# A change to a kernel

A Trainium2 kernel in raw Bass. Each change is traced through the code before it is run; then its result is given, and at the end why.

## The inputs

From the reference program:

~~~python
D_MODEL = 1024
BATCH = 1
SEQ = 512
DEPTH = 1
HEAD_DIM = 64
ATTN_HEADS = 8
ATTN_W = ATTN_HEADS * HEAD_DIM
CONV_W = 256
MEM_HEADS = 4
MEM_W = MEM_HEADS * HEAD_DIM
MIX_W = ATTN_W + CONV_W + MEM_W
N_MEM = 256
DILATED_PATTERNS = ((128, 1), (512, 4), (2048, 16))
ROPE_THETA = 500000.0
ROT_DIM = HEAD_DIM // 4
CONV_K = 31
FFN_CONV_K = 3
D_FF = 2816
IN_COLS = 3 * ATTN_W + 2 * CONV_W + MEM_W
SPLITS = (ATTN_W, 2 * ATTN_W, 3 * ATTN_W, 3 * ATTN_W + 2 * CONV_W)
NORM_EPS = 1e-6
NEG_INF = -1e30
DEPTH_2 = 2
FOX_HEADS = 8
NSA_HEADS = 8
NSA_KV_HEADS = 2
NSA_GROUP = NSA_HEADS // NSA_KV_HEADS
CMP_BLOCK = 32
CMP_STRIDE = 16
CMP_HIDDEN = 4 * HEAD_DIM
SEL_BLOCK = 64
SEL_TOPK = 16
WINDOW = 512
Q_BLOCK = 128
ROPE_DIM = HEAD_DIM // 4
D_FF_2 = 4 * D_MODEL
RMS_EPS = 1e-6
FORGET_BIAS_INIT = 3.0
FORCE_SCORE = 1e6
NEG_BIG = -1e30
FOX_W = FOX_HEADS * HEAD_DIM
NSA_W = NSA_HEADS * HEAD_DIM
KV_W = NSA_KV_HEADS * HEAD_DIM
D_IN = sum(SPLITS_2)
def setup_inputs(seed=0):
    out = dict(first_inputs(seed))
    for name, value in second_inputs(seed + 1).items():
        if name != "x":
            out[name + "_2"] = value
    return out
def setup_inputs(seed=0):
    import zlib
    import numpy as np
    out = dict(_drawn_inputs(seed))
    spreads = {}
    factors = {'mix_norm_g': 6.98,
     'mem_norm_g': 8.0,
     'q_norm_g': 8.0,
     'k_norm_g': 8.0,
     'mq_norm_g': 8.0,
     'mk_norm_g': 8.0,
     'conv_dw_b': 4.167,
     'conv_ln_g': 6.126,
     'conv_ln_b': 7.287,
     'ffn_norm_g': 3.717,
     'ffn_dw_b': 3.722,
     'norm_mix_2': 7.44,
     'b_forget_2': 5.378,
     'cmp_pos_2': 8.0,
     'cmp_b1_2': 8.0,
     'cmp_b2_2': 8.0,
     'norm_mlp_2': 3.831,
     'norm_final_2': 2.867}
    for name, (base, spread) in spreads.items():
        noise = np.random.default_rng([zlib.crc32(name.encode()), seed]).standard_normal(out[name].shape)
        drawn = base * np.exp(spread * noise) if base else spread * noise
        out[name] = __import__('jax').numpy.asarray(drawn.astype(out[name].dtype))
    for name, factor in factors.items():
        out[name] = (out[name] * factor).astype(out[name].dtype)
    return out
~~~

## The kernel

This version passes the check below. Parts that the changes do not touch are left out, as marked.

~~~python
import numpy as np
import concourse.bass as bass
from concourse import mybir
from contextlib import ExitStack
P = 128
S = 512
D = 1024
DC = D // P
HD = 64
NMEM = 256
CONV_K, CONV_W = 31, 256
HALO = CONV_K // 2
FF1, FF2 = 2816, 4096
LAYERS = 2
CMP_LEN, CMP_STEP = 32, 16
NCMP = (S - CMP_LEN) // CMP_STEP + 1
EPS = 1e-6
BIG = 1e30
TT = S // P
RING = 3
SINES_AT = 7
B_IN1, B_OUT1, B_UP1, B_DOWN1 = 0, 22, 30, 74
DOWN1_BLOCKS = 3
B_L = B_DOWN1 + DC * DOWN1_BLOCKS
# ... lines 25 to 29 left out
LAYER_BLOCKS = UPDOWN + 64
NBLOCKS = B_L + LAYERS * LAYER_BLOCKS
_PAR = [("mix_g", 8), ("mem_g", 8), ("q_g", 1), ("k_g", 1), ("mq_g", 1), ("mk_g", 1), ("inv_freq", 1),
# ... lines 33 to 37 left out
             (f"w2_k{_l}", 2 * P), (f"w2_v{_l}", P)]
PAR, _at = {}, 0
for _n, _w in _PAR:
    PAR[_n] = (_at, _w)
    _at += _w
NPAR = _at
EARLY = PAR["ffn_g"][0]
def build(nc, xT, memT, positions, wstream, params, fconst, bconst, lncount, trig2, out):
    dt = mybir.dt
    f32, f32r, bf16 = dt.float32, dt.float32r, dt.bfloat16
    ALU, ACT, AX = mybir.AluOpType, mybir.ActivationFunctionType, mybir.AxisListType
    ctx = ExitStack()
    with ctx:
        KIB = 1024
        base = 16512
        def at(name, shape, dtype, offset):
            return nc.alloc_sbuf_tensor_at(name, [P, *shape], dtype, offset=base + offset)
        def sem(name):
            return ctx.enter_context(nc.semaphore(name))
# ... lines 57 to 62 left out
        R = 84 * KIB
        T = R + 88 * KIB
# ... lines 65 to 67 left out
        qm = at("qm", [2, S], f32, R + 32 * KIB)
        km = at("km", [2, NMEM], f32, R + 36 * KIB)
        vm = at("vm", [2, 256], f32, R + 40 * KIB)
        conv_in = at("conv_in", [2, S + 2 * HALO], f32, R + 42 * KIB)
        lnr = at("lnr", [TT], f32, R + 59 * KIB)
        lni = at("lni", [TT], f32, R + 59 * KIB + 64)
        sqc = at("sqc", [2, S], f32, R + 83 * KIB)
        lny = at("lny", [2, S], f32, R + 83 * KIB)
        sqm = at("sqm", [2, NMEM], f32, R + 83 * KIB)
        accm = at("accm", [NMEM], f32, R + 85 * KIB)
        conv_acc = at("conv_acc", [2, S], f32, R + 47 * KIB)
        lnc = at("lnc", [TT, S], f32, R + 67 * KIB)
        srow = at("srow", [4, S], f32, R + 51 * KIB)
# ... lines 81 to 126 left out
        rt = at("rt", [S], f32, T + 4 * KIB)
# ... lines 128 to 130 left out
        acc = t1
# ... lines 132 to 135 left out
        yout = at("yout", [DC, S], f32, 52 * KIB)
        Q = T + 16 * KIB
# ... lines 138 to 147 left out
        rs = at("rs", [S], f32, Q + 64 + 1024 + 512)
        csc = at("csc", [2, 32], f32, Q + 64 + 1024 + 512 + 2048)
        assert base + Q + 64 + 1024 + 512 + 2048 + 256 <= nc.sbuf_usable_end
        ident, rot, headmean, mean1024, mean256 = (fc[:, i * P:(i + 1) * P] for i in range(5))
# ... lines 152 to 155 left out
        headsel = bc[:, 5 * P + 4 * 248:].rearrange("p (h n) -> p h n", h=8)
        def pcol(name, i=0, n=1):
            a = PAR[name][0] + i
            return par[:, a:a + n]
        ps = [ctx.enter_context(nc.psum_tensor(f"bank{i}", [P, S], f32)) for i in range(8)]
        w_loaded = [sem(f"w_loaded{i}") for i in range(RING)]
        zero_set, w_rounded, w_split, blocks_done = sem("zero_set"), sem("w_rounded"), sem("w_split"), sem("blocks_done")
        x_loaded = [sem(f"x_loaded{n}") for n in range(4)]
        mem_loaded, par_loaded, mask_loaded, pos_loaded, lnc_loaded = (
            sem(n) for n in ("mem_loaded", "par_loaded", "mask_loaded", "pos_loaded", "lnc_loaded"))
        norm_sq, norm_sum, norm_rt, norm_hi, norm_lo = (
            sem(n) for n in ("norm_sq", "norm_sum", "norm_rt", "norm_hi", "norm_lo"))
        par_early, fc_loaded, norm_cols = sem("par_early"), sem("fc_loaded"), sem("norm_cols")
        norm_acc, norm_ri, norm_row = sem("norm_acc"), sem("norm_ri"), sem("norm_row")
        csc_kept, trig_scaled = sem("csc_kept"), sem("trig_scaled")
        rs_kept, rs_applied, rope_in, gated = sem("rs_kept"), sem("rs_applied"), sem("rope_in"), sem("gated")
        act_took, dve_took, dve_chain, act_chain = (
            sem(n) for n in ("act_took", "dve_took", "dve_chain", "act_chain"))
        qk_sq, qk_sum, qk_var, qk_rt, qk_ri, qk_wide, qk_row, qk_raw, qk_final, rope_sum = (
            sem(n) for n in ("qk_sq", "qk_sum", "qk_var", "qk_rt", "qk_ri", "qk_wide", "qk_row", "qk_raw", "qk_final",
                             "rope_sum"))
# ... lines 177 to 198 left out
        TAKER = {"q": "dve", "k": "dve", "qm": "act", "km": "act", "v": "act", "vm": "act", "ga": "dve",
# ... lines 200 to 202 left out
        def tile(kind, i, block, n, bank=None):
            who = TAKER[kind]
            taken[who] += 1
            tiles.append((kind, i, block, n, len(tiles) % 4 if bank is None else bank, who, taken[who]))
            return len(tiles) - 1
# ... lines 208 to 210 left out
        QK = {t: e for e, t in enumerate(t for t in IN1 if tiles[t][0] in ("q", "k", "qm", "km"))}
        ROPE = {t: n for n, t in enumerate(t for t in IN1 if tiles[t][0] in ("q", "k"))}
        TURNED = {t: n for n, t in enumerate(t for t in IN1 if tiles[t][0] in ("v", "vm"))}
        def tokens(t):
            return NMEM if tiles[t][0] in ("km", "vm") else S
# ... lines 216 to 221 left out
        V_SEQ = {4: 0, 5: 1, 0: 2, 1: 3, 2: 4, 3: 5}
        LIN = []
# ... lines 224 to 240 left out
        def idx_of_rope(t):
            return tiles[t][1] + (4 if tiles[t][0] == "kr" else 0)
        def filled(t):
            return tiles[t][2] + tiles[t][3]
        def took(t):
            return (act_took if tiles[t][5] == "act" else dve_took), tiles[t][6]
        def first_sq(c):
            return sq[:, 0, :] if c == 0 else sq[:, 1, :] if c == DC - 1 else ps[6 + c % 2][:, :]
        def mem_sq(c):
            return sqm[:, c % 2, :] if c in (0, DC - 1) else ps[(6, 4)[c % 2]][:, 0:NMEM]
        NORM_AFTER = {2: OUT1, 3: DN1, 4: LIN[0]["out"], 5: LIN[0]["down1"], 6: LIN[1]["out"], 7: LIN[1]["down1"]}
        SCALED = {}
        for t in IN1[0:4] + UP1 + [t for ph in LIN for t in ph["in"] if tiles[t][0] in ("gate", "kz", "cmp", "v")]:
            SCALED[t] = len(SCALED) + 1
        NORM_G = {0: "mix_g", 1: "mem_g", 2: "ffn_g", 3: "norm_mix0", 4: "norm_mlp0", 5: "norm_mix1",
                  6: "norm_mlp1", 7: "norm_final"}
        T_ORDER = (0, 2, 1, 3)
        U1 = ([("b1", 2 * p + r, t) for p in range(4) for t in range(TT) for r in range(2)]
              + [("mem", 2 * p + r, t) for p in range(2) for t in range(TT) for r in range(2)])
        UF = [("fox", 2 * p + r, t) for p in range(4) for t in T_ORDER for r in range(2)]
        UN = [(k, p + 4 * r, t) for p in range(4) for both in ((0, 3), (1, 2)) for k in ("sel", "win")
# ... lines 262 to 268 left out
        NU = len(units)
        def width(u):
            kind, _, t = units[u][:3]
            return S if kind == "b1" else NMEM if kind == "mem" else P * (t + 1)
        LIN_OF = {FIRST["fox", l]: l for l in range(LAYERS)}
        GATED = ("sel", "win")
        def col_of(u):
            return (u + 16) % 64
        def s_bank(u):
            first = (2, 7, 0, 1) if units[u][3:] == (0,) else (0, 1, 2, 7)
            return ps[first[u % 4]]
        def in_place(u):
            return units[u][0] in GATED
        def exponentials(u):
            return s_bank(u)[:, 0:width(u)] if in_place(u) else prow[:, u % 4, 0:width(u)]
        def output(u):
            kind, h, t = units[u][:3]
            cols_ = slice(t * P, (t + 1) * P)
            if kind in ("b1", "mem"):
                c = h // 2 + (6 if kind == "mem" else 0)
                return mix_hi[:, c, cols_], mix_lo[:, c, cols_]
            if kind == "fox":
                return ya_hi[:, h // 2, cols_], ya_lo[:, h // 2, cols_]
            raise AssertionError(kind)
        def group_output(u):
            _, h, t = units[u][:3]
            t2 = units[u + 2][2]
            return [y[:, h % 4, :].rearrange("p (t n) -> p t n", n=P)[:, t:t2 + 1:t2 - t, :] for y in (yn_hi, yn_lo)]
        def outputs_before(u):
            pairs = sum(1 for v in range(0, u, 2) if units[v][0] not in GATED)
            return pairs + sum(1 for v in range(0, u, 4) if units[v][0] == "win")
        RUNS = [(RING, B_L + TURNS), (B_L + TURNS + 24, B_L + LAYER_BLOCKS + TURNS),
# ... lines 301 to 303 left out
        def _(sp):
            sp.dma_start(w_raw[:, 0, :], wstream[0]).then_inc(w_loaded[0], 16)
            for n in range(4):
                sp.dma_start(x[:, 2 * n:2 * n + 2, :], xT[:, 2 * n:2 * n + 2, :]).then_inc(x_loaded[n], 16)
            for s in range(1, RING):
                sp.dma_start(w_raw[:, s, :], wstream[s]).then_inc(w_loaded[s], 16)
            sp.dma_start(mem_x[:, :, :], memT).then_inc(mem_loaded, 16)
            def load(slot, b, unsplit_before=False):
                if unsplit_before:
                    sp.wait_ge(blocks_done, b + (1 - RING))
                else:
                    sp.wait_ge(w_split, b + (1 - RING))
                sp.dma_start(w_raw[:, slot, :], wstream[b]).then_inc(w_loaded[slot], 16)
            for b in range(RING, SINES_AT):
                load(b % RING, b)
            sp.wait_ge(trig_packed, 1)
            sp.wait_ge(trig_filled, 2)
            for n, full in enumerate((sin1, cos1)):
                for row in (0, 8, 64, 72):
                    sp.dma_start(full[row:row + 8, :].rearrange("f (a j) -> f a j", a=16),
                                 trig[:, n, :]).then_inc(trig_ready, 16)
            for b0, b1 in RUNS:
                b0 = max(b0, SINES_AT)
                with sp.Fori(0, (b1 - b0) // RING) as turn:
                    for j in range(RING):
                        load((b0 + j) % RING, turn * RING + (b0 + j))
                for b in range(b0 + (b1 - b0) // RING * RING, b1):
                    load(b % RING, b)
                if b1 < NBLOCKS:
                    with sp.Fori(0, 4) as turn:
                        for j in range(6):
                            load((b1 + j) % RING, turn * 6 + (b1 + j), unsplit_before=j in (3, 5))
        @block.gpsimd
        def _(pool):
            def split(slot, loads, b, first=False):
                pool.wait_ge(w_loaded[slot], loads * 16)
                if not first:
                    pool.wait_ge(blocks_done, b + (1 - RING))
                nc.gpsimd.tensor_tensor(w_hi[:, slot, :], w_raw[:, slot, :], zeros,
                                        ALU.add).then_inc(w_rounded, 1)
                pool.wait_ge(w_rounded, b + 1)
                nc.gpsimd.tensor_tensor(w_lo[:, slot, :], w_raw[:, slot, :], w_hi[:, slot, :].bitcast(f32),
                                        ALU.subtract).then_inc(w_split, 1)
            nc.gpsimd.memset(zero[:, :], 0.0).then_inc(zero_set, 1)
            nc.gpsimd.memset(cos1[:, :], 1.0).then_inc(trig_filled, 1)
            nc.gpsimd.memset(sin1[:, :], 0.0).then_inc(trig_filled, 1)
            zeros = bass.AP(zero[:, :].tensor, zero[:, :].offset, [zero[:, :].ap[0], [0, 1024]])
            pool.wait_ge(zero_set, 1)
            for s in range(RING):
                split(s, 1, s, first=True)
            def split_run(b0, b1):
                with pool.Fori(0, (b1 - b0) // RING) as turn:
                    for j in range(RING):
                        split((b0 + j) % RING, turn + ((b0 + j) // RING + 1), turn * RING + (b0 + j))
                for b in range(b0 + (b1 - b0) // RING * RING, b1):
                    split(b % RING, b // RING + 1, b)
            for n, (b0, b1) in enumerate(RUNS):
                split_run(b0, b1)
                if b1 < NBLOCKS:
                    with pool.Fori(0, 4) as turn:
                        for j in range(6):
                            slot, loads = (b1 + j) % RING, turn * 2 + ((b1 + j) // RING + 1)
                            if j in (0, 2):
                                pool.wait_ge(w_loaded[slot], loads * 16)
                                pool.wait_ge(w_split, turn * 6 + (b1 + j))
                                pool.sem_inc(w_rounded, 1)
                                pool.sem_inc(w_split, 1)
                            else:
                                split(slot, loads, turn * 6 + (b1 + j))
        @block.tensor
        def _(pe):
            last_on_bank = {}
            def linear(t, hi, lo, cols_, chunks, ready=None, first_chunk=0, last=True, base=0, part=None):
                kind, i, block_, n, bank, _, _ = tiles[t]
                c0, c1 = part or (0, chunks)
                if c0 == 0:
                    if bank in last_on_bank:
                        pe.wait_ge(*took(last_on_bank[bank]))
                    last_on_bank[bank] = t
                for c in range(c0, c1):
                    b_, j = block_ + (c + base) // 8, (c + base) % 8
                    if j == 0 or c == 0:
                        pe.wait_ge(w_split, b_ + 1)
                    if ready is not None:
                        pe.wait_ge(ready[0], ready[1] + c + 1)
                    wh, wl = w_hi[:, b_ % RING, j * P:(j + 1) * P], w_lo[:, b_ % RING, j * P:(j + 1) * P]
                    a_h, a_l = hi[:, first_chunk + c, 0:cols_], lo[:, first_chunk + c, 0:cols_]
                    nc.tensor.matmul(ps[bank][:, 0:cols_], wh, a_h, start=c == 0, stop=False)
                    nc.tensor.matmul(ps[bank][:, 0:cols_], wh, a_l, start=False, stop=False)
                    mm = nc.tensor.matmul(ps[bank][:, 0:cols_], wl, a_h, start=False, stop=c == chunks - 1)
                    if last and (j == 7 or c == chunks - 1):
                        mm.then_inc(blocks_done, 1)
            def linear_w1(t, half):
                kind, n, block_, _, bank, _, _ = tiles[t]
# ... lines 398 to 400 left out
                for c in range(8 * half, 8 * half + 8):
                    b_, j = block_ + c // 8 * 2, c % 8
                    if j == 0:
                        pe.wait_ge(w_split, b_ + 1)
                    mm = nc.tensor.matmul(ps[bank][:, 0:2 * NCMP], w_raw[:, b_ % RING, j * P:(j + 1) * P],
                                          cmp_g[:, n // 2, c * 2 * NCMP:(c + 1) * 2 * NCMP], start=c == 0, stop=c == 15)
                    if j == 7:
                        mm.then_inc(blocks_done, 1)
            def norm_mean(n, cols_=S):
                last = (DC - 1) % 2
                for part in range(2):
                    if part == 0:
                        pe.wait_ge(norm_acc, (DC - 2) * (n + 1))
                        if n == 1:
                            pe.wait_ge(rs_kept, 1)
                        elif n == 2:
                            pe.wait_ge(qk_final, len(QK))
                        elif n > 2:
                            pe.wait_ge(rs_kept, n - 1)
                    else:
                        pe.wait_ge(norm_sq, DC * (n + 1))
                    src = (sq if n != 1 else sqm)[:, last, :] if part else (acc if n != 1 else accm)[:, :]
                    for t in range(cols_ // P):
                        mm = nc.tensor.matmul(ps[7][:, t:t + 1], src[:, t * P:(t + 1) * P], mean1024[:, 0:1],
                                              start=part == t == 0, stop=part == 1 and t == cols_ // P - 1)
                mm.then_inc(norm_sum, 1)
            def norm_spread(n, cols_=S):
                pe.wait_ge(norm_ri, max(n, 1))
                for t in range(cols_ // P):
                    col = ri[:, t:t + 1]
                    mm = nc.tensor.matmul(ps[7][:, t * P:(t + 1) * P], bass.AP(col.tensor, col.offset, [col.ap[0], [0, P]]),
                                          ident, start=True, stop=True)
                mm.then_inc(norm_row, 1)
            def norm(n):
                norm_mean(n)
                norm_spread(n)
            def linear_pair(ta, tb, ready, n=None):
                for c in range(DC):
                    linear(ta, hn_hi, hn_lo, S, DC, ready, part=(c, c + 1))
                    linear(tb, hn_hi, hn_lo, S, DC, part=(c, c + 1))
                    if n is not None and c == 3:
                        norm_mean(n)
                if n is not None:
                    norm_spread(n)
            def turn_tile(src, bank, n, rows=P):
                for t in range(n):
                    mm = nc.tensor.transpose(ps[bank][:, t * rows:(t + 1) * rows], src[0:rows, t * P:(t + 1) * P],
                                             ident[0:rows, 0:rows])
                return mm
            def rotate(n, src, cols_=S):
                if 0 < n <= len(ROPE):
                    pe.wait_ge(rope_sum, n)
                elif n:
                    pe.wait_ge(roped, n - len(ROPE))
                nc.tensor.matmul(ps[5][:, 0:cols_], rot, src, start=True, stop=True).then_inc(rotated, 1)
            def scores(i, u0, freed):
                kind, w = units[i][0], width(i)
# ... lines 458 to 481 left out
            def turn(j, u0):
                for u in (j, j + 1):
                    pe.wait_ge(p_scaled, u + 1)
                    if u - 2 >= u0:
                        pe.wait_ge(p_kept, u - 1)
                    for c in range(width(u) // P):
                        mm = nc.tensor.transpose(ps[4 + u % 2][:, c * P:(c + 1) * P],
                                                 prow[:, u % 4, c * P:(c + 1) * P], ident)
                    mm.then_inc(p_turned, 1)
# ... lines 491 to 572 left out
            def conv_mean():
                pe.wait_ge(conv_taps, 2 * CONV_K)
                for c in range(2):
                    mm = nc.tensor.matmul(ps[3][:, :], mean256, conv_acc[:, c, :], start=c == 0, stop=c == 1)
                mm.then_inc(ln_sum, 1)
            def conv_variance():
                pe.wait_ge(ln_sq, 2)
                for t in range(TT):
                    for c in range(2):
                        mm = nc.tensor.matmul(ps[3][:, t:t + 1], sqc[:, c, t * P:(t + 1) * P], mean256[:, 0:1],
                                              start=c == 0, stop=c == 1)
                mm.then_inc(ln_sum, 1)
            def between1(i):
                if i == 4:
                    pe.wait_ge(ln_ri, 1)
                    for t in range(TT):
                        col = lni[:, t:t + 1]
                        mm = nc.tensor.matmul(ps[3][:, t * P:(t + 1) * P],
                                              bass.AP(col.tensor, col.offset, [col.ap[0], [0, P]]), ident,
                                              start=True, stop=True)
                    mm.then_inc(ln_row, 1)
# ... lines 594 to 606 left out
                if step == 4:
                    pe.wait_ge(c_prob, done + 1)
                    for g in range(2):
                        mm = nc.tensor.transpose(ps[3][:, g * P:(g + 1) * P],
                                                 cprob[:, 4 * g:4 * g + 4, :].rearrange("p a b -> p (a b)"), ident)
                    mm.then_inc(c_turned, 1)
            first_free = [took(IN1[19]), took(IN1[20]), took(IN1[21]), (qk_final, len(QK))]
            for i in range(len(IN1) + 2):
                if i < len(IN1):
                    t = IN1[i]
                    if tiles[t][0] in ("km", "vm"):
                        linear(t, mn_hi, mn_lo, NMEM, DC, (norm_lo, DC) if tiles[t][:2] == ("km", 0) else None)
                    elif i == 0:
# ... lines 620 to 624 left out
                    elif i == len(IN1) - 1:
                        linear(t, hn_hi, hn_lo, S, DC, part=(0, 6))
                        conv_variance()
                        pe.wait_ge(lnc_loaded, 16)
                        pe.wait_ge(qk_final, QK[IN1[15]] + 1)
                        scores(0, 0, first_free)
                        linear(t, hn_hi, hn_lo, S, DC, part=(6, DC))
# ... lines 632 to 685 left out
                linear(t, hid1_hi, hid1_lo, S, 22, (ff_lo, 0) if n == 0 else None)
            roped_n, v_done = len(ROPE), len(TURNED)
            for l in range(LAYERS):
                ph = LIN[l]
                jobs = ph["in"]
                on_bank = {tiles[t][4]: t for t in jobs}
                spare = (norm_row, 3 + 2 * l)
                first_free = [spare if b == 7 else took(on_bank[b]) for b in ((2, 7, 0, 1) if l == 0 else (0, 1, 2, 7))]
                for i in range(len(jobs) + 2):
                    if i == 0:
                        pe.wait_ge(mask_loaded, 16)
                    if i < len(jobs) and tiles[jobs[i]][0] == "w1":
                        if tiles[jobs[i]][1] % 2 == 0:
# ... lines 699 to 770 left out
                    if half == 0:
                        linear_pair(up[0], up[1], (norm_lo, DC * (4 + 2 * l)), 4 + 2 * l)
                    for t in up[2 * (1 - half):]:
                        linear(t, hn_hi, hn_lo, S, DC)
                    for n, t in enumerate(ph[f"down{half}"]):
                        linear(t, hid_hi, hid_lo, S, 16, (ff_lo, 22 + 32 * l + 16 * half) if n == 0 else None)
            norm(7)
        @block.scalar
        def _(act):
            A = nc.scalar.activation
            act.dma_start(par[:, 0:EARLY], params[:, 0:EARLY]).then_inc(par_early, 16)
            act.dma_start(fc[:, :], fconst).then_inc(fc_loaded, 16)
            def norm_first(n, src, hi):
                for c in range(DC):
                    if n == 0 and c % 2 == 0:
                        act.wait_ge(x_loaded[c // 2], 16)
                    if n == 0 and c == 0:
                        act.wait_ge(par_early, 16)
                    A(hi[:, c, :], src[:, c, :], ACT.Identity, scale=pcol(NORM_G[n], c)).then_inc(norm_hi, 1)
                    if n == 0 and c % 2 == 1:
                        if c > 1:
                            act.wait_ge(norm_lo, c - 1)
                        A(ps[5][:, :], src[:, c, :], ACT.Identity, scale=pcol(NORM_G[n], c)).then_inc(norm_gx, 1)
            def norm_first_squares(n, src):
                for c in range(DC):
                    if n == 0 and c >= 3:
                        act.wait_ge(norm_acc, c - 2)
                    elif n and c >= 2:
                        act.wait_ge(norm_acc, (DC - 2) * n + max(c - 2, 1))
                    A(first_sq(c) if n == 0 else mem_sq(c), src[:, c, :], ACT.Square).then_inc(norm_sq, 1)
            def norm_first_root(n, cols_=S):
                act.wait_ge(norm_sum, n + 1)
                A(rt[:, 0:cols_ // P], ps[7][:, 0:cols_ // P], ACT.Sqrt, bias=pcol("eps")).then_inc(norm_rt, 1)
            def norm(n, src):
                for c in range(DC):
                    act.wait_ge(dve_took, tiles[NORM_AFTER[n][c]][6])
                    if c >= 2:
                        act.wait_ge(norm_acc, (DC - 2) * n + max(c - 2, 1))
                    else:
                        act.wait_ge(norm_sum, n)
                    A(sq[:, c % 2, :], src[:, c, :], ACT.Square).then_inc(norm_sq, 1)
                act.wait_ge(norm_sum, n + 1)
                A(rt[:, 0:TT], ps[7][:, 0:TT], ACT.Sqrt, bias=pcol("eps")).then_inc(norm_rt, 1)
            def norm_ahead(n, ts_):
                for c in range(DC):
                    act.wait_ge(dve_took, tiles[ts_[c]][6])
                    A(hn_hi[:, c, :], x[:, c, :], ACT.Identity, scale=pcol(NORM_G[n], c)).then_inc(norm_hi, 1)
                    if c >= 2:
                        act.wait_ge(norm_acc, (DC - 2) * n + max(c - 2, 1))
                    else:
                        act.wait_ge(norm_sum, n)
                    A(sq[:, c % 2, :], x[:, c, :], ACT.Square).then_inc(norm_sq, 1)
                act.wait_ge(norm_sum, n + 1)
                A(rt[:, 0:TT], ps[7][:, 0:TT], ACT.Sqrt, bias=pcol("eps")).then_inc(norm_rt, 1)
                act.wait_ge(norm_row, n)
                A(rs[:, :], ps[7][:, :], ACT.Copy).then_inc(rs_kept, 1)
            def exp_row(u):
                kind, w = units[u][0], width(u)
                act.wait_ge(row_min, u + 1)
                src = srow[:, u % 4, :] if kind == "b1" else s_bank(u)[:, 0:w]
                k = col_of(u)
                ins = A(exponentials(u), src, ACT.Exp, scale=-1.0, bias=cols[:, 0, k:k + 1], accum_out=cols[:, 1, k:k + 1])
                if kind not in GATED:
                    ins.then_inc(row_exp, 1)
                else:
                    ins.then_inc(row_sum, 1)
                    act.wait_ge(row_sum, sum(1 for v in units[:u + 1] if v[0] in GATED))
                    _, h, t = units[u][:3]
                    a_ = 3 * h + (1 if kind == "sel" else 2)
                    A(cols[:, 3, k:k + 1], cols[:, 1, k:k + 1], ACT.Copy, scale=gates[:, t, a_:a_ + 1]).then_inc(row_exp, 1)
            def keep_turned(u):
                act.wait_ge(p_turned, u + 1)
                A(pT[:, u % 4, 0:width(u)], ps[4 + u % 2][:, 0:width(u)], ACT.Copy).then_inc(p_kept, 1)
            def attend(u0, u1, un=None, gate_tiles=()):
                for i in range(u0, u1 + 4 if un is None else un + 4, 2):
# ... lines 846 to 868 left out
            def compressed(u0, n):
                t, step = n // 8, n % 8
                done = TT * LIN_OF[u0] + t
                if step == 3:
                    act.wait_ge(c_shift, done + 1)
                    if t:
                        act.wait_ge(c_turned, done)
                    A(cprob[:, :, 0:NCMP], crow[:, 0:8 * NCMP].rearrange("p (h n) -> p h n", h=8), ACT.Exp,
                      scale=-1.0).then_inc(c_exp, 1)
                if step == 5:
                    act.wait_ge(c_turned, done + 1)
                    A(cprobT[:, t, :], ps[3][:, 0:256], ACT.Copy).then_inc(c_kept, 1)
# ... lines 881 to 994 left out
            for l in range(LAYERS):
# ... lines 996 to 1049 left out
                for half in range(2):
                    for i, t in enumerate(ph[f"up{half}"]):
# ... lines 1052 to 1057 left out
                        act.wait_ge(ff_sq, n - 21)
                        A(hid_hi[:, i, :], sq[:, n % 2, :], ACT.Copy).then_inc(ff_hi, 1)
            norm(7, x)
            for c in range(DC):
                act.wait_ge(out_full, c + 1)
                act.dma_start(out[:, c, :], yout[:, c, :]).then_inc(out_stored, 16)
            act.wait_ge(out_stored, 16 * DC)
        @block.vector
        def _(dve):
            V = nc.vector
            chain = [0]
            def link(ins):
                chain[0] += 1
                ins.then_inc(dve_chain, 1)
                dve.wait_ge(dve_chain, chain[0])
            def norm_add(n, c, cols_=S):
                dve.wait_ge(norm_sq, DC * n + c + 1)
                if c > 1:
                    dve.wait_ge(norm_acc, (DC - 2) * n + c - 1)
                run, q_ = (accm, sqm) if n == 1 else (acc, sq)
                V.tensor_tensor(run[:, 0:cols_], q_[:, 0, 0:cols_] if c == 1 else run[:, 0:cols_],
                                first_sq(c) if n == 0 else mem_sq(c) if n == 1 else q_[:, c % 2, 0:cols_],
                                ALU.add).then_inc(norm_acc, 1)
            def norm_inverse(n, cols_=S):
                dve.wait_ge(norm_rt, n + 1)
                V.reciprocal(ri[:, 0:cols_ // P], rt[:, 0:cols_ // P]).then_inc(norm_ri, 1)
            def scale(t):
                dve.wait_ge(blocks_done, filled(t))
                bank = ps[tiles[t][4]]
                V.tensor_tensor(bank[:, :], bank[:, :], rs[:, :], ALU.mult).then_inc(rs_applied, 1)
            def norm(n, src):
                norm_inverse(n)
                dve.wait_ge(norm_row, n)
                for c in range(DC):
                    V.scalar_tensor_tensor(out=yout[:, c, :], in0=src[:, c, :], scalar=pcol(NORM_G[n], c), in1=ps[7][:, :],
                                           op0=ALU.mult, op1=ALU.mult).then_inc(out_full, 1)
            def norm_low(n, src, hi, lo, chunks):
                for c in chunks:
                    dve.wait_ge(norm_hi, DC * n + c + 1)
                    V.scalar_tensor_tensor(out=lo[:, c, :], in0=src[:, c, :], scalar=pcol(NORM_G[n], c),
                                           in1=hi[:, c, :].bitcast(f32), op0=ALU.mult, op1=ALU.subtract).then_inc(norm_lo, 1)
            def norm_columns(n, cols_=S):
                a, b = (0, TT) if n == 0 else (TT, TT + cols_ // P)
                dve.wait_ge(norm_rt, n + 1)
                V.tensor_scalar(cols[:, 3, a:b], ps[7][:, 0:b - a], EPS, EPS, ALU.add, ALU.mult)
                V.reciprocal(cols[:, 2, a:b], rt[:, 0:b - a]).then_inc(norm_cols, 1)
            taps = [0]
            def conv_tap():
# ... lines 1106 to 1123 left out
            def between1(i):
                if i == 6:
                    dve.wait_ge(ln_row, 1)
                    for c in range(2):
                        V.scalar_tensor_tensor(out=lny[:, c, :], in0=conv_acc[:, c, :], scalar=pcol("ln_g", c),
                                               in1=ps[3][:, :], op0=ALU.mult, op1=ALU.mult).then_inc(ln_full, 1)
# ... lines 1130 to 1165 left out
            def scale_rows(j):
                kind, h, t = units[j][:3]
                k = col_of(j)
                r, total = cols[:, 2, k:k + 2], cols[:, 3 if kind in GATED else 1, k:k + 2]
                dve.wait_ge(row_exp, j + 2)
                link(V.reciprocal(r, total))
                for u in (j, j + 1):
                    V.tensor_scalar(prow[:, u % 4, 0:width(u)], exponentials(u), r[:, u - j:u - j + 1], None,
                                    ALU.mult).then_inc(p_scaled, 1)
            def write_output(j, hi, lo, n):
                dve.wait_ge(pv_done, outputs_before(j) + 1)
                src = ps[6][:, 0:n]
                if len(hi.shape) == 3:
                    src = src.rearrange("p (h n) -> p h n", n=P)
                V.tensor_copy(hi, src).then_inc(o_hi, 1)
                dve.wait_ge(o_hi, outputs_before(j) + 1)
                V.tensor_tensor(lo, src, hi.bitcast(f32), ALU.subtract).then_inc(o_lo, 1)
# ... lines 1183 to 1215 left out
            def add_residual(ts_, n=None):
                for m, t in enumerate(ts_):
                    dve.wait_ge(blocks_done, filled(t))
                    V.tensor_tensor(x[:, m, :], ps[tiles[t][4]][:, :], x[:, m, :], ALU.add).then_inc(dve_took, 1)
                    if n is not None and 2 <= m < DC - 1:
                        norm_add(n, m - 1)
                    if n is not None and n < 7:
                        dve.wait_ge(norm_hi, DC * n + m + 1)
                        V.scalar_tensor_tensor(out=hn_lo[:, m, :], in0=x[:, m, :], scalar=pcol(NORM_G[n], m),
                                               in1=hn_hi[:, m, :].bitcast(f32), op0=ALU.mult,
                                               op1=ALU.subtract).then_inc(norm_lo, 1)
                    if n is not None and m == DC - 1:
                        norm_add(n, m - 1)
            dve.wait_ge(par_early, 16)
            for c in range(DC):
                gx = ps[4 + c % 2][:, :]
                if c % 2 == 0:
                    dve.wait_ge(x_loaded[c // 2], 16)
                if c >= 2:
# ... lines 1235 to 1247 left out
            TWO_PI = 2 * np.pi
# ... lines 1249 to 1251 left out
            MAGIC = 12582912.0
            PI = 3.1415925
# ... lines 1254 to 1270 left out
            for i in range(len(IN1) + 2):
# ... lines 1272 to 1328 left out
                if 0 <= i - 2 < len(IN1) and IN1[i - 2] in QK:
# ... lines 1330 to 1333 left out
                    if t in ROPE:
# ... lines 1335 to 1339 left out
                        else:
                            V.tensor_tensor(k1[:, idx, :], ps[7][:, :], part[:, :], ALU.mult).then_inc(qk_final, 1)
                    elif kind == "qm":
                        dve.wait_ge(qk_raw, e + 1)
                        V.tensor_tensor(qm[:, idx, :], ps[7][:, :], qm[:, idx, :], ALU.mult).then_inc(qk_final, 1)
                    else:
                        dve.wait_ge(qk_raw, e + 1)
                        V.tensor_tensor(km[:, idx, :], ps[7][:, 0:w], km[:, idx, :], ALU.mult).then_inc(qk_final, 1)
                for _ in range(IN1_TAPS.get(i, 0)):
                    conv_tap()
            attend(0, len(U1))
            for c in range(2):
                dve.wait_ge(ln_hi, c + 1)
                V.tensor_tensor(mix_lo[:, 4 + c, :], lny[:, c, :], mix_hi[:, 4 + c, :].bitcast(f32),
                                ALU.subtract).then_inc(ln_lo, 1)
            add_residual(OUT1, 2)
            norm_inverse(2)
            dve.wait_ge(rs_kept, 2)
            for j in range(22 + 1):
                for k in range(2):
                    if j < 22:
                        scale(UP1[2 * j + k])
                    p_ = j - 1
# ... lines 1363 to 1382 left out
            for l in range(LAYERS):
                ph = LIN[l]
                dve.wait_ge(blocks_done, B_L + l * LAYER_BLOCKS)
                V.memset(kc[:, :, :], 0.0)
                V.memset(vbd[:, :, :], 0.0)
                link(V.memset(c3[:, :], 0.0))
                norm_inverse(3 + 2 * l)
                jobs = ph["in"]
                dve.wait_ge(trig2_loaded, 16 * (l + 1))
                V.tensor_copy(csc[:, :, 0:NCMP],
                              cs2[:, :, CMP_LEN - 1:CMP_LEN - 1 + CMP_STEP * (NCMP - 1) + 1:CMP_STEP]).then_inc(csc_kept, 1)
                dve.wait_ge(rs_kept, 3 + 2 * l)
                for i in range(len(jobs) + 2):
                    if 0 <= i - 2 < len(jobs) and tiles[jobs[i - 2]][0] in ("qr", "kr"):
# ... lines 1397 to 1491 left out
                for m in range(DC):
                    fox_, nsa_ = ph["mix"][m]
                    dve.wait_ge(blocks_done, filled(fox_))
                    if m:
                        dve.wait_ge(mix_full, DC * l + m)
# ... lines 1497 to 1501 left out
                    V.tensor_tensor(tmp[:, m % 3, :], mt[:, 0, :], mt[:, 1, :], ALU.add).then_inc(mix_full, 1)
                    dve.wait_ge(mix_rounded, DC * l + m + 1)
                    V.scalar_tensor_tensor(out=mx_lo[:, m, :], in0=tmp[:, m % 3, :], scalar=0.5,
                                           in1=mx_hi[:, m, :].bitcast(f32), op0=ALU.mult,
                                           op1=ALU.subtract).then_inc(mix_split, 1)
                add_residual(ph["out"], 4 + 2 * l)
                norm_inverse(4 + 2 * l)
                dve.wait_ge(rs_kept, 4 + 2 * l)
                for half in range(2):
                    up = ph[f"up{half}"]
                    for i in range(len(up) + 1):
                        n = 22 + 32 * l + 16 * half + i
                        if i < len(up):
                            dve.wait_ge(blocks_done, filled(up[i]))
                            if n >= 25:
                                dve.wait_ge(ff_sq, n - 24)
                            V.scalar_tensor_tensor(out=tmp[:, n % 3, :], in0=ps[tiles[up[i]][4]][:, :], scalar=0.0,
                                                   in1=rs[:, :], op0=ALU.max, op1=ALU.mult).then_inc(dve_took, 1)
                        if i:
                            dve.wait_ge(ff_hi, n)
# ... lines 1522 to 1525 left out
def _blocks(w, chunks=8):
    k, m = w.shape
    kc_, mt_ = k // P, m // P
    w = w.reshape(kc_, P, mt_, P).transpose(2, 1, 0, 3)
    pad = -kc_ % 8
    if pad:
        w = np.concatenate([w, np.zeros((mt_, P, pad, P), w.dtype)], axis=2)
    return w.reshape(mt_, P, (kc_ + pad) // 8, 1024).transpose(0, 2, 1, 3).reshape(-1, P, 1024)
# ... lines 1534 to 1536 left out
    at = {"ga": (glu, 0, 256), "gg": (glu, 128, 256), "q": (w, 0, P), "k": (w, 512, P), "v": (w, 1024, P),
          "qm": (w, 2048, P), "km": (kvm, 0, P), "vm": (kvm, 256, P)}
# ... lines 1539 to 1571 left out
    def put(name, a):
        at, w = PAR[name]
        par[:a.shape[0], at:at + w] = a
    def chunks(v):
        return v.reshape(-1, P).T
# ... lines 1577 to 1607 left out
def _inv_freq():
    f = np.float32
    return np.power(f(500000.0), -np.arange(0, 16, 2, dtype=f) / f(16)).astype(f)
# ... lines 1611 to 1645 left out
def kernel(**inputs):
# ... lines 1647 to 1650 left out
    arrays = {
        "xT": np.ascontiguousarray(i["x"][0].T.reshape(DC, P, S).transpose(1, 0, 2)),
        "memT": np.ascontiguousarray(i["mem"][0].T.reshape(DC, P, NMEM).transpose(1, 0, 2)),
        "positions": np.tile(i["positions"].reshape(16, 32), (8, 1)),
# ... lines 1655 to 1658 left out
    aps = [nc.dram_tensor(n, a.shape, mybir.dt.from_np(a.dtype), kind="ExternalInput").ap() for n, a in arrays.items()]
    out = nc.dram_tensor("out", (P, DC, S), mybir.dt.float32, kind="ExternalOutput").ap()
# ... lines 1661 to 1664 left out
~~~

## The check

Each version is built for the chip and then run in the instruction-level simulator with its race detector on. The run must end, and the outputs must be finite and agree with the reference within bounds. A version can fail by a data race, a semaphore race, a deadlock, NaN or inf, wrong values, a read of memory that it has not written, or a refusal by the build. The simulator fills memory that was never written with NaN and refuses most reads of bytes that still belong to an earlier tile.

## Change 1, to the kernel above

~~~diff
--- before.py
+++ after.py
@@ -41,6 +41,7 @@
     PAR[_n] = (_at, _w)
     _at += _w
 NPAR = _at
+WAKE = 20
 EARLY = PAR["ffn_g"][0]
 def build(nc, xT, memT, positions, wstream, params, fconst, bconst, lncount, trig2, out):
     dt = mybir.dt
@@ -71,6 +72,7 @@
         conv_in = at("conv_in", [2, S + 2 * HALO], f32, R + 42 * KIB)
         lnr = at("lnr", [TT], f32, R + 59 * KIB)
         lni = at("lni", [TT], f32, R + 59 * KIB + 64)
+        wake = at("wake", [S], bf16, R + 86 * KIB)
         sqc = at("sqc", [2, S], f32, R + 83 * KIB)
         lny = at("lny", [2, S], f32, R + 83 * KIB)
         sqm = at("sqm", [2, NMEM], f32, R + 83 * KIB)
@@ -159,7 +161,7 @@
             return par[:, a:a + n]
         ps = [ctx.enter_context(nc.psum_tensor(f"bank{i}", [P, S], f32)) for i in range(8)]
         w_loaded = [sem(f"w_loaded{i}") for i in range(RING)]
-        zero_set, w_rounded, w_split, blocks_done = sem("zero_set"), sem("w_rounded"), sem("w_split"), sem("blocks_done")
+        wake_set, zero_set, w_rounded, w_split, blocks_done = sem("wake_set"), sem("zero_set"), sem("w_rounded"), sem("w_split"), sem("blocks_done")
         x_loaded = [sem(f"x_loaded{n}") for n in range(4)]
         mem_loaded, par_loaded, mask_loaded, pos_loaded, lnc_loaded = (
             sem(n) for n in ("mem_loaded", "par_loaded", "mask_loaded", "pos_loaded", "lnc_loaded"))
@@ -248,6 +250,8 @@
             return sq[:, 0, :] if c == 0 else sq[:, 1, :] if c == DC - 1 else ps[6 + c % 2][:, :]
         def mem_sq(c):
             return sqm[:, c % 2, :] if c in (0, DC - 1) else ps[(6, 4)[c % 2]][:, 0:NMEM]
+        def adds_before(n):
+            return (DC - 2) * n + max(n - 2, 0)
         NORM_AFTER = {2: OUT1, 3: DN1, 4: LIN[0]["out"], 5: LIN[0]["down1"], 6: LIN[1]["out"], 7: LIN[1]["down1"]}
         SCALED = {}
         for t in IN1[0:4] + UP1 + [t for ph in LIN for t in ph["in"] if tiles[t][0] in ("gate", "kz", "cmp", "v")]:
@@ -406,6 +410,13 @@
                                           cmp_g[:, n // 2, c * 2 * NCMP:(c + 1) * 2 * NCMP], start=c == 0, stop=c == 15)
                     if j == 7:
                         mm.then_inc(blocks_done, 1)
+            def norm_rows(n):
+                pe.wait_ge(norm_acc, adds_before(n + 1))
+                if n == 2:
+                    pe.wait_ge(qk_final, len(QK))
+                else:
+                    pe.wait_ge(norm_rt, n)
+                nc.tensor.matmul(ps[7][:, :], mean1024, acc[:, :], start=True, stop=True).then_inc(norm_sum, 1)
             def norm_mean(n, cols_=S):
                 last = (DC - 1) % 2
                 for part in range(2):
@@ -413,10 +424,6 @@
                         pe.wait_ge(norm_acc, (DC - 2) * (n + 1))
                         if n == 1:
                             pe.wait_ge(rs_kept, 1)
-                        elif n == 2:
-                            pe.wait_ge(qk_final, len(QK))
-                        elif n > 2:
-                            pe.wait_ge(rs_kept, n - 1)
                     else:
                         pe.wait_ge(norm_sq, DC * (n + 1))
                     src = (sq if n != 1 else sqm)[:, last, :] if part else (acc if n != 1 else accm)[:, :]
@@ -431,17 +438,12 @@
                     mm = nc.tensor.matmul(ps[7][:, t * P:(t + 1) * P], bass.AP(col.tensor, col.offset, [col.ap[0], [0, P]]),
                                           ident, start=True, stop=True)
                 mm.then_inc(norm_row, 1)
-            def norm(n):
-                norm_mean(n)
-                norm_spread(n)
             def linear_pair(ta, tb, ready, n=None):
                 for c in range(DC):
                     linear(ta, hn_hi, hn_lo, S, DC, ready, part=(c, c + 1))
                     linear(tb, hn_hi, hn_lo, S, DC, part=(c, c + 1))
                     if n is not None and c == 3:
-                        norm_mean(n)
-                if n is not None:
-                    norm_spread(n)
+                        norm_rows(n)
             def turn_tile(src, bank, n, rows=P):
                 for t in range(n):
                     mm = nc.tensor.transpose(ps[bank][:, t * rows:(t + 1) * rows], src[0:rows, t * P:(t + 1) * P],
@@ -610,6 +612,9 @@
                         mm = nc.tensor.transpose(ps[3][:, g * P:(g + 1) * P],
                                                  cprob[:, 4 * g:4 * g + 4, :].rearrange("p a b -> p (a b)"), ident)
                     mm.then_inc(c_turned, 1)
+            pe.wait_ge(wake_set, 1)
+            for _ in range(WAKE):
+                nc.tensor.matmul(ps[7][:, :], wake[:, 0:P], wake[:, :], start=True, stop=True)
             first_free = [took(IN1[19]), took(IN1[20]), took(IN1[21]), (qk_final, len(QK))]
             for i in range(len(IN1) + 2):
                 if i < len(IN1):
@@ -689,7 +694,7 @@
                 ph = LIN[l]
                 jobs = ph["in"]
                 on_bank = {tiles[t][4]: t for t in jobs}
-                spare = (norm_row, 3 + 2 * l)
+                spare = (norm_rt, 4 + 2 * l)
                 first_free = [spare if b == 7 else took(on_bank[b]) for b in ((2, 7, 0, 1) if l == 0 else (0, 1, 2, 7))]
                 for i in range(len(jobs) + 2):
                     if i == 0:
@@ -774,7 +779,7 @@
                         linear(t, hn_hi, hn_lo, S, DC)
                     for n, t in enumerate(ph[f"down{half}"]):
                         linear(t, hid_hi, hid_lo, S, 16, (ff_lo, 22 + 32 * l + 16 * half) if n == 0 else None)
-            norm(7)
+            norm_rows(7)
         @block.scalar
         def _(act):
             A = nc.scalar.activation
@@ -805,25 +810,23 @@
                 for c in range(DC):
                     act.wait_ge(dve_took, tiles[NORM_AFTER[n][c]][6])
                     if c >= 2:
-                        act.wait_ge(norm_acc, (DC - 2) * n + max(c - 2, 1))
+                        act.wait_ge(norm_acc, adds_before(n) + max(c - 2, 1))
                     else:
                         act.wait_ge(norm_sum, n)
                     A(sq[:, c % 2, :], src[:, c, :], ACT.Square).then_inc(norm_sq, 1)
                 act.wait_ge(norm_sum, n + 1)
-                A(rt[:, 0:TT], ps[7][:, 0:TT], ACT.Sqrt, bias=pcol("eps")).then_inc(norm_rt, 1)
+                A(rt[:, :], ps[7][:, :], ACT.Sqrt, bias=pcol("eps")).then_inc(norm_rt, 1)
             def norm_ahead(n, ts_):
                 for c in range(DC):
                     act.wait_ge(dve_took, tiles[ts_[c]][6])
                     A(hn_hi[:, c, :], x[:, c, :], ACT.Identity, scale=pcol(NORM_G[n], c)).then_inc(norm_hi, 1)
                     if c >= 2:
-                        act.wait_ge(norm_acc, (DC - 2) * n + max(c - 2, 1))
+                        act.wait_ge(norm_acc, adds_before(n) + max(c - 2, 1))
                     else:
                         act.wait_ge(norm_sum, n)
                     A(sq[:, c % 2, :], x[:, c, :], ACT.Square).then_inc(norm_sq, 1)
                 act.wait_ge(norm_sum, n + 1)
-                A(rt[:, 0:TT], ps[7][:, 0:TT], ACT.Sqrt, bias=pcol("eps")).then_inc(norm_rt, 1)
-                act.wait_ge(norm_row, n)
-                A(rs[:, :], ps[7][:, :], ACT.Copy).then_inc(rs_kept, 1)
+                A(rt[:, :], ps[7][:, :], ACT.Sqrt, bias=pcol("eps")).then_inc(norm_rt, 1)
             def exp_row(u):
                 kind, w = units[u][0], width(u)
                 act.wait_ge(row_min, u + 1)
@@ -1073,7 +1076,7 @@
             def norm_add(n, c, cols_=S):
                 dve.wait_ge(norm_sq, DC * n + c + 1)
                 if c > 1:
-                    dve.wait_ge(norm_acc, (DC - 2) * n + c - 1)
+                    dve.wait_ge(norm_acc, adds_before(n) + c - 1)
                 run, q_ = (accm, sqm) if n == 1 else (acc, sq)
                 V.tensor_tensor(run[:, 0:cols_], q_[:, 0, 0:cols_] if c == 1 else run[:, 0:cols_],
                                 first_sq(c) if n == 0 else mem_sq(c) if n == 1 else q_[:, c % 2, 0:cols_],
@@ -1081,15 +1084,18 @@
             def norm_inverse(n, cols_=S):
                 dve.wait_ge(norm_rt, n + 1)
                 V.reciprocal(ri[:, 0:cols_ // P], rt[:, 0:cols_ // P]).then_inc(norm_ri, 1)
+            def norm_factor(n):
+                dve.wait_ge(norm_rt, n + 1)
+                V.reciprocal(rs[:, :], rt[:, :]).then_inc(rs_kept, 1)
             def scale(t):
                 dve.wait_ge(blocks_done, filled(t))
                 bank = ps[tiles[t][4]]
                 V.tensor_tensor(bank[:, :], bank[:, :], rs[:, :], ALU.mult).then_inc(rs_applied, 1)
             def norm(n, src):
-                norm_inverse(n)
-                dve.wait_ge(norm_row, n)
+                norm_factor(n)
+                dve.wait_ge(rs_kept, n)
                 for c in range(DC):
-                    V.scalar_tensor_tensor(out=yout[:, c, :], in0=src[:, c, :], scalar=pcol(NORM_G[n], c), in1=ps[7][:, :],
+                    V.scalar_tensor_tensor(out=yout[:, c, :], in0=src[:, c, :], scalar=pcol(NORM_G[n], c), in1=rs[:, :],
                                            op0=ALU.mult, op1=ALU.mult).then_inc(out_full, 1)
             def norm_low(n, src, hi, lo, chunks):
                 for c in chunks:
@@ -1224,8 +1230,9 @@
                         V.scalar_tensor_tensor(out=hn_lo[:, m, :], in0=x[:, m, :], scalar=pcol(NORM_G[n], m),
                                                in1=hn_hi[:, m, :].bitcast(f32), op0=ALU.mult,
                                                op1=ALU.subtract).then_inc(norm_lo, 1)
-                    if n is not None and m == DC - 1:
-                        norm_add(n, m - 1)
+                    if n is not None and m >= DC - 2:
+                        norm_add(n, m)
+            V.memset(wake[:, :], 0.0).then_inc(wake_set, 1)
             dve.wait_ge(par_early, 16)
             for c in range(DC):
                 gx = ps[4 + c % 2][:, :]
@@ -1353,7 +1360,7 @@
                 V.tensor_tensor(mix_lo[:, 4 + c, :], lny[:, c, :], mix_hi[:, 4 + c, :].bitcast(f32),
                                 ALU.subtract).then_inc(ln_lo, 1)
             add_residual(OUT1, 2)
-            norm_inverse(2)
+            norm_factor(2)
             dve.wait_ge(rs_kept, 2)
             for j in range(22 + 1):
                 for k in range(2):
@@ -1386,7 +1393,7 @@
                 V.memset(kc[:, :, :], 0.0)
                 V.memset(vbd[:, :, :], 0.0)
                 link(V.memset(c3[:, :], 0.0))
-                norm_inverse(3 + 2 * l)
+                norm_factor(3 + 2 * l)
                 jobs = ph["in"]
                 dve.wait_ge(trig2_loaded, 16 * (l + 1))
                 V.tensor_copy(csc[:, :, 0:NCMP],
@@ -1505,7 +1512,7 @@
                                            in1=mx_hi[:, m, :].bitcast(f32), op0=ALU.mult,
                                            op1=ALU.subtract).then_inc(mix_split, 1)
                 add_residual(ph["out"], 4 + 2 * l)
-                norm_inverse(4 + 2 * l)
+                norm_factor(4 + 2 * l)
                 dve.wait_ge(rs_kept, 4 + 2 * l)
                 for half in range(2):
                     up = ph[f"up{half}"]
~~~

### Trace

1. The hunks in order.
 - `WAKE = 20` is a new constant.
 - `wake` is new: bf16 [512], 1 KiB at R+86 KiB.
 - The semaphore `wake_set` is new.
 - `adds_before(n)` is a new count for `norm_acc`.
 - `norm_rows` is new: one fp32 matmul into `ps[7]`, incrementing `norm_sum`.
 - `norm_mean` loses its waits for n >= 2.
 - PE `norm` goes, and `linear_pair` calls `norm_rows`.
 - 20 matmuls from `wake` into `ps[7]` come before the first tile.
 - `spare` becomes `(norm_rt, 4 + 2 * l)`.
 - The end calls `norm_rows(7)`.
 - The ACT root in `norm` and `norm_ahead` fills all of `rt`, and `norm_ahead` no longer copies `rs`.
 - DVE `norm_add` counts change, and `norm_factor` writes `rs` and increments `rs_kept`.
 - The final norm reads `rs`.
 - `add_residual` adds squares up to c=7.
 - DVE memsets `wake`.
 - Four `norm_inverse` calls become `norm_factor`: one by rewriting `norm`, three in the body.

2. Does `norm_acc` add up? `adds_before` gives 12 at n=2, 19 at 3, 26 at 4 and 54 at 8. In `add_residual`, m=2..6 call `norm_add(n, m - 1)`, so c=1..5. Then m=6 calls c=6 and m=7 calls c=7. That is seven adds per norm from n=2, and 12 + 6*7 = 54. The DVE wait `adds_before(n) + c - 1` is the number of earlier adds. The counts agree.

3. Can the new adds block? At m=6, add 6 needs `norm_sq` 8n+7. ACT's square c=6 needs `dve_took` of tile 6, already incremented in that trip, and `adds_before(n) + 4`, met by adds 1..4. At m=7, square c=7 needs add 5, which freed `sq[:, 1]`. Add 7 then gets `norm_sq` 8n+8. No cycle; the slot reuse closes too, since the add that read the slot is the one waited for.

4. Is `acc` overwritten under the matmul? Squares c=0 and 1 of norm n wait for `norm_sum` n, the increment on norm n-1's matmul. Add 1 waits for `norm_sq` 8n+2, after both. Thus the previous read of `acc` is complete. `norm_rows` waits for `adds_before(n + 1)`, so every add has landed.

5. Is the matmul's result right? `mean1024` is [128,128] as stationary, with `acc` [128,512] moving, and the output is one fp32 bank of 512 columns. `conv_mean` uses `mean256` in the same form. If the constant fills all its columns, as `mean256` must in `conv_mean`, every partition gets the row of means. Its values lie in left-out `_constants`. `sqrt` with `eps` followed by `V.reciprocal` gives the factor formerly spread through `ident`.

6. Who orders `rs` and `rt`? Norm n's root takes `norm_rt` to n+1, and `norm_factor` waits for n+1. `rs_kept` was 1 from norm 0, and norm 2 makes it 2, norm 3 makes it 3, norm 7 makes it 7. From norm 2 on the DVE waits are 2, 3+2l, 4+2l and `dve.wait_ge(rs_kept, n)` with 7. Each stands between the reciprocal and the first printed reader of `rs`. `rt` is declared [S], 2 KiB, so the wider write stays inside its tensor. Its neighbours or aliases around T+4 KiB are left out and decide nothing here.

7. Is `ps[7]` free for `norm_rows`? For n=3 it waits for `norm_rt` 3, which norm 2's root gives after reading the bank. For n=7 it waits for 7, from norm 6. For n=2 it keeps `qk_final`. `spare` at l=0 is `norm_rt` 4, norm 3's read of the bank, and at l=1 it is 6, norm 5's read. These close by the root's increment.

8. Is `wake` written before its read? DVE issues `V.memset(wake[:, :], 0.0).then_inc(wake_set, 1)` before its first wait, and PE does `pe.wait_ge(wake_set, 1)`. The operands are bf16 from SBUF, [128,128] by [128,512], into an fp32 bank, all legal. Bytes R+86 to R+87 KiB overlap `sqc` and `lny` (R+83 to R+87). `accm` ends at R+86 and `sqm` at R+85. `sqc` belongs to the convolution statistics, well after PE's first tiles. No conflict in the printed names.

9. What else uses `ps[7]` at the start? The wake lines are `for _ in range(WAKE): nc.tensor.matmul(ps[7][:, :], ...)`, with no `then_inc`. `first_sq(c)` returns `ps[6 + c % 2]` for c=1..6, so c=1, 3 and 5 are `ps[7]`. ACT writes them in `norm_first_squares(0, ...)` by `A(first_sq(c) ..., ACT.Square)`, and DVE reads them in `norm_add`.

10. Does something order the wake matmuls before ACT's square c=1? Inside `norm_first_squares` the only n=0 wait is `norm_acc` >= c-2 from c=3, incremented by DVE. The waits of `norm_first` are `x_loaded`, `par_early` and `norm_lo`, from DMA and DVE. DVE's printed start waits for `par_early` and `x_loaded`. `wake_set` orders only memset before matmul, not matmul before anything. PE's completions first become visible through a `blocks_done` or `norm_sum`. `norm_sum` for norm 0 needs `norm_acc` 6, hence needs these squares first, so it cannot be their guard. `blocks_done` of the first tiles could guard if ACT waited for it in the left-out caller; no printed helper does so.

11. Might elapsed time separate them? The twenty matmuls take about 20 * 427 ns cold, near 8.5 us, while ACT first scales eight chunks of x as they arrive. That may keep them apart in one run, but it is timing and not a wait. The Trainium skill's PSUM page says a TensorE write and a ScalarE write on one bank and quadrant at once raise `PSUM_COLLISION`, and that the hardware does not arbitrate. A matmul with `start=True` would also replace squares with zeros. The same holds against DVE's read of `ps[7]` at c=1: it waits only for ACT's `norm_sq`.

12. Weighing. The rewritten norms from n=2 on close in counts, buffers and banks. The first fault met is at the kernel's beginning: the wake matmuls and the norm 0 squares share `ps[7]` with no semaphore between PE and ACT. The forecast is a data race on that bank. The doubt left is the unprinted ACT call site, which could hold a wait on PE.

Verdict before the run: it fails with a data race (chance of passing: 17 in 100).

### Result

The version failed with a data race.

~~~text
PsumBankConflict: PSUM bank conflict (core 0): Activation WRITE(bank7) and the earlier PE WRITE(bank7) both use PSUM bank 7, partitions 0-31, and nothing orders them: the earlier instruction is PE instruction #20 and engine Activation is only synchronized with PE instructions through #0.
Prior Instruction I-702 :  PE Matmult out=[dt.float32@bank7_set:[[512, 128], [1, 512]]] in=[dt.bfloat16@wake_64_set:[[512, 128], [1, 512]], dt.bfloat16@wake_64_set:[[512, 128], [1, 128]]] start_tensor_calc=True stop_tensor_calc=True tile_size=(128, 128) tile_position=(0, 0) 
Current Instruction I-12612 : ACT Activation out=[dt.float32@bank7_set:[[512, 128], [1, 512]]] in=[dt.float32@x_52_set+512:[[4096, 128], [1, 512]], 0, 1, 0] func=ActivationFunctionType.Square  update:S[norm_sq]++1
~~~

## Trying a fix

Steps 9 and 10 found it: the earlier PE write is wake matmul #20, the Activation write is the bank 7 square raising `norm_sq`, and Activation knows PE only through #0. The wake output must leave bank 7; the first tile's bank is overwritten by PE itself.

~~~diff
--- before.py
+++ after.py
@@ -615,5 +615,5 @@
             pe.wait_ge(wake_set, 1)
             for _ in range(WAKE):
-                nc.tensor.matmul(ps[7][:, :], wake[:, 0:P], wake[:, :], start=True, stop=True)
+                nc.tensor.matmul(ps[tiles[IN1[0]][4]][:, :], wake[:, 0:P], wake[:, :], start=True, stop=True)
             first_free = [took(IN1[19]), took(IN1[20]), took(IN1[21]), (qk_final, len(QK))]
             for i in range(len(IN1) + 2):
~~~

The first tile's bank comes from `len(tiles) % 4` unless given, so norm 0's squares in banks 6 and 7 and scaled copies in 4 and 5 stay clear. PE writes that bank in queue order, and its taker waits for `blocks_done`. No semaphore count changes. The risks are a left-out early user of the bank, an unprinted alias of `wake` or the wider `rt`, and a left-out wait on `norm_row`. The printed later counts close, so passing is likely. Chance of passing: 82 in 100.

The patched version passed the check.

The run confirms that moving the wake output off bank 7 removes the reported conflict and that nothing behind it fails the check; the patched version was not run on a chip. The patch cures the fault without a new wait. All twenty matmuls and the rewritten norms stay, so no part of the change is given up. That no left-out line uses the bank early was a guess, and the race detector reported no such use.

## Why change 1 failed

The rule comes from the message and from the Trainium skill's PSUM page: two engines that use one bank and quadrant need an order between them. Before the change, the earliest use of bank 7 by PE that the printed helpers show is in `norm_mean`, which for norm 0 waits for `norm_acc` 6; its call for norm 0 is left out.

By the same page, an overlap on a chip raises `PSUM_COLLISION`, and a colliding write by ACT is mostly dropped. Whether the two overlap there is not run.

The trace in hindsight. Steps 9 and 10 decided it, and both hold: no increment on the wake matmuls, and no wait on PE before ACT's square of c=1. The counts 12, 19, 26 and 54 recount correctly. Step 10 left open a wait at the ACT call site, which is left out; the message settles that doubt. Step 11's 8.5 us holds the cold rate for all twenty matmuls, although the Trainium skill's TensorE page has the array's clock double after roughly 4 us of sustained matmuls, so it is probably too high; the estimate is not run and carried no weight. Step 5 relied on the contents of `mean1024`, which are not printed. The patched version keeps the rewritten norms and passes, which supports steps 2 to 7 in the simulator.

To carry over. When warm-up matmuls with an unused result are put before a kernel's first work, list every other engine's accesses to their PSUM bank and quadrants, including scratch chosen by a helper such as `first_sq`. Find the waits that order each such access after the matmuls, or the matmuls after it; a wait of the matmuls on their input does not put them ahead of an access by an engine that waits for nothing from PE.
